# A change to a kernel

A Trainium2 kernel in raw Bass. Each change is traced through the code before it is run; then its result is given, and at the end why.

## The inputs

From the reference program:

~~~python
D_MODEL = 1024
BATCH = 1
SEQ = 1024
DEPTH = 1
DEC_BATCH = 1
DEC_SEQ = 64
PAST_LEN = 2048
CHUNK = 64
D_SSM = 512
SSM_GROUP = 16
N_GROUPS = D_SSM // SSM_GROUP
N_STATE = 64
N_HEADS = 8
N_KV_HEADS = 2
HEAD_DIM = 64
D_ATTN = N_HEADS * HEAD_DIM
KV_GROUP = N_HEADS // N_KV_HEADS
ROPE_DIM = HEAD_DIM // 4
ROPE_THETA = 500000.0
IDX_HEADS = 8
IDX_DIM = 64
TOPK_KEYS = 256
Q_BLOCK = 64
N_EXPERTS = 64
MOE_TOPK = 6
D_EXPERT = 256
D_SHARED = 256
ROUTED_SCALE = 2.5
MOE_BLOCK = 128
LN_EPS = 1e-5
ALPHA = (2 * DEPTH) ** 0.25
BETA = (8 * DEPTH) ** -0.25
IN_WIDTHS = (D_SSM, D_ATTN, N_KV_HEADS * HEAD_DIM, N_KV_HEADS * HEAD_DIM,
             IDX_HEADS * IDX_DIM, IDX_DIM, IDX_HEADS, 2 * D_MODEL)
IN_SPLITS = tuple(int(s) for s in np.cumsum(IN_WIDTHS)[:-1])
D_IN = sum(IN_WIDTHS)
kernel_name = "hybrid_s5_dsa_moe_stream_step"
~~~

The reference program's inputs, by name, type and shape:

~~~text
x_prompt: float32 [1, 1024, 1024]
x_sample: float32 [1, 64, 1024]
cache_k: float32 [1, 1, 2048, 2, 64]
cache_v: float32 [1, 1, 2048, 2, 64]
cache_idx_k: float32 [1, 1, 2048, 64]
state_ssm_re: float32 [1, 1, 32, 64]
state_ssm_im: float32 [1, 1, 32, 64]
w_in: float32 [1, 1024, 3912]
ssm_a_re: float32 [1, 32, 64]
ssm_a_im: float32 [1, 32, 64]
ssm_log_dt: float32 [1, 32]
ssm_b_re: float32 [1, 32, 64, 16]
ssm_b_im: float32 [1, 32, 64, 16]
ssm_c_re: float32 [1, 32, 16, 64]
ssm_c_im: float32 [1, 32, 16, 64]
ssm_d: float32 [1, 512]
w_glu: float32 [1, 512, 2048]
w_attn_proj: float32 [1, 512, 1024]
w_out: float32 [1, 1024, 1024]
ln1_g: float32 [1, 1024]
ln1_b: float32 [1, 1024]
w_router: float32 [1, 1024, 64]
router_bias: float32 [1, 64]
w_exp_gu: float32 [1, 64, 1024, 512]
w_exp_down: float32 [1, 64, 256, 1024]
w_sh_gu: float32 [1, 1024, 512]
w_sh_down: float32 [1, 256, 1024]
ln2_g: float32 [1, 1024]
ln2_b: float32 [1, 1024]
~~~

## The kernel

This version passes the check below. Parts that the changes do not touch are left out, as marked.

~~~python
from contextlib import ExitStack
import numpy as np
import concourse.bass as bass
from concourse import mybir
F32, I32, U32 = mybir.dt.float32, mybir.dt.int32, mybir.dt.uint32
ALU, ACT, AX = mybir.AluOpType, mybir.ActivationFunctionType, mybir.AxisListType
P = 128
DM = 1024
SEQ, DEC, PAST = 1024, 64, 2048
T = SEQ + DEC
NT = 9
DK = DM // P
# ... lines 13 to 20 left out
NE, MK, DE = 64, 6, 256
# ... lines 22 to 28 left out
NBP = NB_MAX + 2
# ... lines 30 to 45 left out
        self.fills, self.turn, self.at, self.counts, self.reader = [0] * 8, {}, {}, {}, [None] * 8
# ... lines 47 to 50 left out
        before = [self.reader[b] for b in range(first, first + n)]
        self.at[key] = (first, self.fills[first:first + n])
# ... lines 53 to 58 left out
def layer_program(nc, a, out):
    banks = Banks()
    with ExitStack() as ctx:
# ... lines 62 to 71 left out
        psum = ctx.enter_context(nc.psum_tensor("psum", [P, 8, 512], F32))
        arena = sb("arena", [P, 49792])
        def at(off, *shape):
            n = int(np.prod(shape))
            v = arena[:, off:off + n]
            if len(shape) == 1:
                return v
            names = "abcde"[:len(shape)]
            return v.rearrange(f"p ({' '.join(names)}) -> p {' '.join(names)}",
                               **{c: s for c, s in zip(names[1:], shape[1:])})
# ... lines 82 to 104 left out
        zi = at(44064, 2, 640)
        rel = at(45344, 4, 512)
        cikd = at(47392, 16, P)
        rtmp = at(49440, 4, 10, 8)
        y2 = at(32928, BL, DS)
        y2s = at(37024, BL, DS)
        yT = at(41120, 4, T)
        y64 = at(45472, DS)
        wgs = at(R, 2, 16, P)
        sg = at(R + 4096, 4, 384)
        w_q = at(34816, DK, 768)
        qT = at(41088, 4, T)
        zq = at(45440, 2, 768)
        kT = at(R, NKV, KEYS)
        v_tm = at(30400, 25, P)
        kdup = at(33600, 2, 256)
        ckd = at(46976, 4, 256)
        pr = [at(34816 + 2 * SEQ * j, 2, SEQ) for j in range(3)]
        pr_s = [at(8704, 2, PAST + DEC), at(34816, 2, PAST + DEC)]
        pT = at(33600, 2, 512)
        zeros = at(48512, 512)
        aT = at(45440, 4, T)
        wap = at(8704, 2, 12, P)
        sga = at(8704 + 3072, 4, 384)
        w_o = at(R, DK, DM)
        xre = at(47104, 2, DM)
        x1 = at(34816, NT, DM)
        ln1 = at(44032, 2, DM)
        w_sg = at(8704, DK, 2 * DE)
        w_sd = at(32320, 2, DM)
        w_r = at(12800, DK, NE)
        hsh = at(13312, 2, DE)
        hst = at(48000, 4, P)
        gcol = sb("gcol", [P, 2])
        sb64 = sb("sb64", [P, NE])
        gsum = sb("gsum", [P, 2])
        hshT = at(13824, 2, DE)
        rk = at(14336, NT, NE)
        cnt = at(14912, 4, NE)
        oh = at(49152, MK, NE)
        oh2 = at(34368, MK, NE)
        ewg = [at(15424, DK, 2 * DE), at(21568, DK, 2 * DE)]
        ewd = [at(15424 + 4096, 2, DM), at(21568 + 4096, 2, DM)]
# ... lines 148 to 155 stand in the diff
        ident = sb("ident", [P, P])
        tri = sb("tri", [P, P])
        ones = sb("ones", [P, P])
        iota64 = sb("iota64", [P, P])
        rope = sb("rope", [P, NT, 2, 8])
        pst = sb("pst", [P, P])
        ldt = sb("ldt", [P, 2])
        carry = sb("carry", [1, 1])
        par = sb("par", [P, 5, GP])
        sm = sb("sm", [P, 16, GP])
        pw = sb("pw", [P, 2, 9, GP])
        a8 = sb("a8", [P, 2, 2, GP])
        sct = sb("sct", [P, 2, 2, GP])
        dsk = sb("dsk", [GC, NG])
        iws = sb("iws", [P, NT, 8])
        best = sb("best", [P, 8])
        mx = sb("mx", [P, 2, 2, 8])
        mx1 = sb("mx1", [P, 2])
        nbias = sb("nbias", [P, 2, 2])
        rsum = sb("rsum", [P, 2, 2])
        rinv = sb("rinv", [P, 4, 2])
        stats = sb("stats", [P, 2, 6])
        mv = sb("mv", [P, 2])
        lst = sb("lst", [P, 4])
        rsc = sb("rsc", [P, 2, NE])
        rbias = sb("rbias", [P, NE])
        v8 = sb("v8", [P, 8])
        i8 = sb("i8", [P, 8], U32)
        idx = sb("idx", [P, NT, 8])
        gate = sb("gate", [P, NT, 8])
        sel = sb("sel", [P, 2, NE])
        cum = sb("cum", [P, NE])
        slot = sb("slot", [P, NT, 8])
        slot_i = sb("slot_i", [P, NT, 8], I32)
        sblk = sb("sblk", [P, NT, 8])
        sin_ = sb("sin_", [P, NT, 8])
        tokid = sb("tokid", [P, NT])
        tab = sb("tab", [P, 2, NBP])
        tid = [sb(f"tid{u}", [P, 1], I32) for u in range(2)]
        bexp = sb("bexp", [P, 4])
        bexp_i = sb("bexp_i", [P, 1], I32)
        brow = sb("brow", [1, P], I32)
        npair = sb("npair", [1, 8])
# ... lines 199 to 203 left out
        def s(name):
            if name not in S:
                S[name] = sem(name)
            return S[name]
# ... lines 208 to 257 left out
        def _(pe):
# ... lines 259 to 265 left out
            mm, tr = pe.matmul, pe.transpose
            pe.wait_ge(s("constants"), 8)
            for i in range(NT):
                r = rows(i)
                pe.wait_ge(s(x_part(i)), 16)
                for half in range(2):
                    b = claim(("x", i, half), "xT_ready")
                    for q in range(4):
                        k = 4 * half + q
                        last = tr(psum[:, b, q * P:q * P + r], xin[i][0:r, k::DK], ident[0:r, 0:r])
# ... lines 276 to 278 left out
            filled(tr(psum[:, b, 0:80], pst[0:80, :], ident[0:80, 0:80]), "par")
            pe.wait_ge(s("xT_ready"), 2 * NT)
            pe.wait_ge(s("w_u_loaded"), 16)
            for t in range(BL):
                if t == 4:
                    pe.wait_ge(s("c_loaded"), 16 * 32)
                    b = claim("c", "c_turned")
                    for n in range(4):
                        last = tr(psum[:, b, n * P:(n + 1) * P], cst[:, n // 2, n % 2, :], ident[:])
                    filled(last, "c")
                b = claim(("u", t), "u2_ready")
                for k in range(DK):
                    last = mm(psum[:, b, :], xT[:, k, t:SEQ:BL], w_u[:, k, :], start=k == 0, stop=k == DK - 1)
                filled(last, ("u", t))
            b = claim("u_s", "u64_ready")
            for k in range(DK):
                last = mm(psum[0:DEC, b, :], xT[:, k, SEQ:T], w_u[:, k, :], start=k == 0, stop=k == DK - 1)
            filled(last, "u_s")
            pe.wait_ge(s("u2_ready"), BL)
            for q4 in range(8):
                b = claim(("ut", q4), "uT_ready")
                for q in range(4):
                    g = 4 * q4 + q
                    last = tr(psum[:, b, q * P:(q + 1) * P], u2[:, g, :, :].rearrange("p t c -> p (t c)"), ident[:])
# ... lines 303 to 305 left out
            for g in range(NG):
                last = tr(psum[:, b, g * NJS:(g + 1) * NJS],
                          u2s[0:NJS, g, :, :].rearrange("p t c -> p (t c)"), ident[0:NJS, 0:NJS])
            filled(last, "uts")
            pe.wait_ge(s("s5_operators"), 2)
            for q4 in range(8):
                b = claim(("bt", q4), "bopT_ready")
                for q in range(4):
                    n = 4 * q4 + q
                    last = tr(psum[:, b, q * P:(q + 1) * P],
                              ba[:, n // GP, n % GP, :, :].rearrange("p t c -> p (t c)"), ident[:])
# ... lines 317 to 319 left out
            for gp in range(GP):
                b = claim(("b", gp), "b_ready")
                for part_ in range(2):
                    for e in range(2):
                        last = mm(psum[e * 64:(e + 1) * 64, b, part_ * UC:(part_ + 1) * UC],
# ... lines 325 to 328 left out
            for q4 in range(4):
                for e in range(2):
                    claim(("k", q4, e), "k_ready")
                for q in range(4):
                    for e in range(2):
                        b, _ = banks.at["k", q4, e]
                        for part_ in range(2):
                            last = mm(psum[0:GC, b, q * P:(q + 1) * P], bbar[e * 64:(e + 1) * 64, part_, 4 * q4 + q, :],
# ... lines 337 to 340 left out
            def z_index(i):
# ... lines 342 to 344 left out
                for key, c0, n in (("iq", 0, 512), ("ik", 512, 72)):
                    b = claim((key, i), "zi_ready", i + 1)
                    for k in range(DK):
                        last = mm(psum[0:r, b, 0:n], xT[:, k, tok(i)], w_i[:, k, c0:c0 + n],
                                  start=k == 0, stop=k == DK - 1)
                    filled(last, (key, i))
            def turn_index(i):
# ... lines 352 to 354 left out
                filled(tr(psum[:, b, 0:r], zi[0:r, i % 2, 512:640], ident[0:r, 0:r]), ("ikT", i))
                if i in CHOOSING:
                    b = claim(("iqT", i), "iqT_ready")
                    for q in range(4):
                        last = tr(psum[:, b, q * P:q * P + r], zi[0:r, i % 2, q * P:(q + 1) * P], ident[0:r, 0:r])
                    filled(last, ("iqT", i))
            def scores(i):
# ... lines 362 to 366 left out
                for _, c0, n in score_keys(i):
                    for h in range(NH):
                        b = claim(("s", i, c0, h), "rel_ready")
                        e = h % 2
                        filled(mm(psum[0:r, b, 0:n],
# ... lines 372 to 374 left out
            for i in range(NT):
# ... lines 376 to 380 left out
                if i == 7:
                    pe.wait_ge(s("cik_loaded"), 32)
                    for q4 in range(4):
                        b = claim(("cik", q4), "cik_ready")
                        for q in range(4):
                            last = tr(psum[:, b, q * P:(q + 1) * P], cikd[:, 4 * q4 + q, :], ident[:])
# ... lines 387 to 391 left out
            for sample in (1, 0):
                r, j0 = (NJS, NJ + 1) if sample else (NJ, 0)
                o = lambda gp, e: psum[0:r, banks.at["y", sample, gp // 4, e][0], gp % 4 * P:(gp % 4 + 1) * P]
                for gp in range(GP):
                    for e in range(2):
                        if gp % 4 == 0:
                            claim(("y", sample, gp // 4, e), "y2s_ready" if sample else "y_ready")
                        mm(o(gp, e), uT[:, 2 * gp + e, j0:j0 + r], m_op[:, 2 * gp + e, :], start=gp % 4 == 0,
                           stop=False)
                pe.wait_ge(s("state_ready"), 2 - sample)
                for gp in range(GP):
                    for part_ in range(2):
                        for e in range(2):
                            last = mm(o(gp, e), hp[e * 64:(e + 1) * 64, j0:j0 + r, part_, gp],
# ... lines 406 to 411 left out
            for q in range(4):
                last = tr(psum[0:GP, b, q * P:(q + 1) * P], hp[:, (NJ, HC - 1)[q // 2], q % 2, :], ident[:])
            filled(last, "hst")
            for t in range(BL):
                b = claim(("yt", t), "yT_ready")
                for q in range(4):
                    last = tr(psum[:, b, q * P:(q + 1) * P], y2[:, t, q * P:(q + 1) * P], ident[:])
# ... lines 419 to 421 left out
            for q in range(4):
                last = tr(psum[:, b, q * DEC:(q + 1) * DEC], y64[0:DEC, q * P:(q + 1) * P], ident[0:DEC, 0:DEC])
            filled(last, "yts")
            for d in range(DK):
                pe.wait_ge(s(f"wgs_loaded{d % 2}"), 48 * (d // 2 + 1))
                for c, (t0, n) in enumerate(TOK_CHUNKS):
                    for key, w0, src, nk in (("gs", 0, xT, DK), ("glu", 12, yT, 4), ("val", 8, yT, 4)):
# ... lines 429 to 431 left out
                        for k in range(nk):
                            last = mm(psum[:, b, 0:n], wgs[:, d % 2, w0 + k, :], src[:, k, t0:t0 + n],
                                      start=k == 0, stop=k == nk - 1)
                        filled(last, (key, d, c))
            def z_qkv(i):
# ... lines 437 to 439 left out
                for key, c0, n in (("q", 0, 512), ("kv", 512, 256)):
                    b = claim((key, i), "zq_ready", i + 1)
                    for k in range(DK):
                        last = mm(psum[0:r, b, 0:n], xT[:, k, tok(i)], w_q[:, k, c0:c0 + n],
                                  start=k == 0, stop=k == DK - 1)
                    filled(last, (key, i))
            def turn_qkv(i):
# ... lines 447 to 449 left out
                for q in range(4):
                    last = tr(psum[:, b, q * P:q * P + r], zq[0:r, i % 2, q * P:(q + 1) * P], ident[0:r, 0:r])
                filled(last, ("qT", i))
                b = claim(("kT", i), "qT_ready")
                for q in range(2):
                    last = tr(psum[:, b, q * P:q * P + r], kdup[0:r, i % 2, q * P:(q + 1) * P], ident[0:r, 0:r])
                filled(last, ("kT", i))
            def turn_cached(j):
                pe.wait_ge(s(f"ck_loaded{j % 4}"), 32 * (j // 4 + 1))
                b = claim(("ck", j), "ckT_ready")
                for q in range(2):
                    last = tr(psum[:, b, q * P:(q + 1) * P], ckd[:, j % 4, q * P:(q + 1) * P], ident[:])
# ... lines 462 to 470 left out
            def logits(n):
# ... lines 472 to 477 left out
                for c0, m in split(keys(i)[1], 512):
                    for e in range(2):
                        b = claim(("l", n, c0, e), "masked", pool=LOGITS)
                        k0 = keys(i)[0] + c0
                        filled(mm(psum[0:r, b, 0:m], qT[e * 64:(e + 1) * 64, hp_, tok(i)],
                                  kT[e * 64:(e + 1) * 64, hp_ // 2, k0:k0 + m], start=True, stop=True),
                               ("l", n, c0, e))
            def turn_probs(n, q):
# ... lines 486 to 491 left out
                for c in range(gn):
                    k0, w = key_tiles(i)[g0 + c]
                    for e in range(2):
                        last = tr(psum[0:w, b, (2 * c + e) * P:(2 * c + e) * P + r], probs_at(n)[0:r, e, k0:k0 + w],
                                  ident[0:r, 0:r])
                filled(last, ("p", n, q))
            def values(n, q):
# ... lines 499 to 507 left out
                for c in range(gn):
                    k0, w = key_tiles(i)[g0 + c]
                    v0 = k0 // P + (8 if i == NT - 1 else 0)
                    for e in range(2):
                        o = psum[e * 64:(e + 1) * 64, b, (n % 2) * P:(n % 2) * P + r]
                        last = mm(o, v_tm[0:w, v0, (hp_ // 2) * HD:(hp_ // 2 + 1) * HD],
# ... lines 514 to 516 left out
            def sums(n):
                r, b = rows(ATT[n][0]), banks.at[("o", n // 2)][0]
                pe.wait_ge(s("rinv_ready"), n + 1)
                for e in range(2):
                    last = mm(psum[e * 64:(e + 1) * 64, b, (2 + n % 2) * P:(2 + n % 2) * P + r],
                              rinv[0:r, n % 4, e:e + 1].broadcast_to([r, HD]), ident[0:r, 0:r],
# ... lines 523 to 542 left out
            def gate_attention(steps):
                for d, c in steps:
# ... lines 545 to 547 left out
                    for key, w0, src, nk in (("ga", 0, xT, DK), ("ao", 8, aT, 4)):
# ... lines 549 to 551 left out
                        for k in range(nk):
                            last = mm(psum[:, b, 0:n], wap[:, w % 2, w0 + k, :], src[:, k, t0:t0 + n],
# ... lines 554 to 560 left out
            def project(i):
                r = rows(i)
                claim(("wo", i), "res_ready", n=2, pool=SIX)
                for j in range(2):
                    for k in range(DK):
                        last = mm(psum[0:r, banks.at[("wo", i)][0] + j, :], g1[:, k, tok(i)],
                                  w_o[:, k, j * 512:(j + 1) * 512], start=k == 0, stop=k == DK - 1)
                    filled(last, ("wo", i), j)
            def turn_x1(i):
                r = rows(i)
                pe.wait_ge(s("x1_ready"), i + 1)
                for half in range(2):
                    b = claim(("x1", i, half), "x1T_ready", pool=SIX)
                    for q in range(4):
                        last = tr(psum[:, b, q * P:q * P + r], x1[0:r, i, 4 * half + q::DK], ident[0:r, 0:r])
                    filled(last, ("x1", i, half))
            def project_x1(i, key, w, n, reader):
                r = rows(i)
                b = claim((key, i), reader, pool=SIX)
                for k in range(DK):
                    last = mm(psum[0:r, b, 0:n], x1T[:, k, tok(i)], w[:, k, :], start=k == 0, stop=k == DK - 1)
                filled(last, (key, i))
            def rank(i):
# ... lines 584 to 586 left out
                if i > 0:
                    pe.wait_ge(s("cum_ready"), i)
                    mm(psum[0:r, b, 0:NE], ones[:, 0:r], cum[:], start=True, stop=False)
                filled(mm(psum[0:r, b, 0:NE], tri[0:r, 0:r], sel[0:r, i % 2, :], start=i == 0, stop=True), ("rk", i))
            def turn_hidden(i):
# ... lines 592 to 594 left out
                for k in range(2):
                    last = tr(psum[:, b, k * P:k * P + r], hsh[0:r, i % 2, k::2], ident[0:r, 0:r])
                filled(last, ("ht", i))
            def shared_down(i):
# ... lines 599 to 601 left out
                for j in range(2):
                    for k in range(2):
                        last = mm(psum[0:r, banks.at[("sd", i)][0] + j, :], hshT[:, i % 2, k * P:k * P + r],
# ... lines 605 to 608 left out
            def shared_up(i):
                b = claim(("sg", i), "hsh_ready", pool=(6 + i,) if i < 2 else SIX)
                for k in range(DK):
                    last = mm(psum[0:rows(i), b, 0:2 * DE], x1T[:, k, tok(i)], w_sg[:, k, :],
# ... lines 613 to 615 left out
                if i < NT:
                    project(i)
                else:
                    shared_up(i - NT)
                if 0 <= i - 1 < NT:
                    turn_x1(i - 1)
                if 0 <= i - 2 < NT:
                    rank(i - 2)
                if 0 <= i - 1 < NT:
                    pe.wait_ge(s("x1T_ready"), 2 * i)
                    if i == 1:
                        pe.wait_ge(s("w_s_loaded"), 64)
                    project_x1(i - 1, "r", w_r, NE, "rsc_ready")
            for i in range(NT + 1):
                if 2 <= i < NT:
                    shared_up(i)
                if i == 0:
                    pe.wait_ge(s("cum_ready"), NT)
                    b = claim("cnt", "blocks_planned", 1, pool=SIX)
                    filled(mm(psum[:, b, 0:NE], ones[:], cum[:], start=True, stop=True), "cnt")
                else:
                    turn_hidden(i - 1)
                    for m in planned_in(i - 1):
                        if m == 0:
                            claim("tab", "tab_ready", pool=(6,))
                        r, o = rows(m // MK), onehot[:, m % 12, :]
                        pe.wait_ge(s("onehot_ready"), m + 1)
                        pe.wait_ge(s("token_ready"), m + 1)
                        last = mm(psum[:, banks.at["tab"][0], 0:2 * NBP], o[0:r, 0:P], o[0:r, P:P + 2 * NBP],
                                  start=m == 0, stop=m == NT * MK - 1)
                        if m < NT * MK - 1:
                            last.then_inc(s("onehot_used"), 1)
                        else:
                            filled(last, "tab")
                    shared_down(i - 1)
            pe.wait_ge(s("blocks_planned"), 2)
            last_pair = pe.value_load(npair_i[0:1, 1:2], min_val=NE // 2 - 1, max_val=NBP // 2 - 1)
            def turn_rows(u, loads):
                pe.wait_ge(s(f"xg_loaded{u}"), loads)
                for half in range(2):
                    for q in range(4):
                        last = tr(psum[:, half, q * P:(q + 1) * P], xg[u][:, 4 * half + q::DK], ident[:])
                    last.then_inc(s(f"xg_turned{half}"), 1)
# ... lines 659 to 695 stand in the diff
            def ld(dst, src, name, small=False):
                sp.dma_start(dst, src, allow_slow_non_contiguous=small).then_inc(s(name), 16)
            def load_x(a0, a1):
                if a0 == NT - 1:
                    ld(xin[a0][0:DEC, :], a["x_sample"][0], x_part(a0))
                else:
                    ld(at(32928 + a0 * DM, a1 - a0, DM),
                       a["x_prompt"][0, a0 * P:a1 * P, :].rearrange("(t p) f -> p t f", p=P), x_part(a0))
            w_in = a["w_in"][0]
            w_glu = a["w_glu"][0]
            by_chunk = lambda w: w.rearrange("(p k) f -> p k f", k=DK)
            load_x(*X_PARTS[0])
            load_x(*X_PARTS[1])
            flat = lambda ap: ap.rearrange("(q e) n -> q (e n)", e=2)
            for q, name in enumerate(("ssm_a_re", "ssm_a_im")):
                ld(pst[q * GP:(q + 1) * GP, :], flat(a[name][0]), "params_loaded")
            for q, name in enumerate(("state_ssm_re", "state_ssm_im")):
                ld(pst[(q + 2) * GP:(q + 3) * GP, :], flat(a[name][0, 0]), "params_loaded")
            ld(ldt[64:80, :], a["ssm_log_dt"][0].rearrange("(q e) -> q e", e=2), "params_loaded")
            for part_ in X_PARTS[2:]:
                load_x(*part_)
            ld(w_u, by_chunk(w_in[:, 0:DS]), "w_u_loaded")
            for q, name in enumerate(("ssm_b_re", "ssm_b_im")):
                ld(braw[:, q, :, :], a[name][0].rearrange("(q e) n c -> (e n) q c", e=2), "b_loaded")
            for q, name in enumerate(("ssm_c_re", "ssm_c_im")):
                for half in range(2):
                    for g8 in range(8):
                        g = 16 * half + 2 * g8
                        ld(cst[g8 * GC:(g8 + 1) * GC, q, half, :].rearrange("c (e n) -> c e n", e=2),
                           a[name][0, g:g + 2].rearrange("e c n -> c e n"), "c_loaded")
            ld(dsk[:], a["ssm_d"][0].rearrange("(g c) -> c g", c=GC), "d_loaded", small=True)
            ld(rope[:], a["rope_table"].rearrange("(t p) a f -> p t a f", p=P), "rope_loaded")
            sp.wait_ge(s("u64_ready"), 1)
            for t in range(BL):
                ld(u2s[0:NJS, :, t, :], u64[t:DEC:BL, :].rearrange("p (g c) -> p g c", c=GC), "u2s_ready")
            sp.wait_ge(s("uT_ready"), 9)
            ld(w_i, by_chunk(w_in[:, 1280:1864]), "w_i_loaded")
            sp.wait_ge(s("s5_operators"), 4)
            ld(kpad_d.rearrange("g c (l o) -> c g l o", o=GC), kpad, "kpad_stored")
            sp.wait_ge(s("kpad_stored"), 16)
            for t in range(BL):
                ld(m_op[t * GC:(t + 1) * GC, :, :],
                   kpad_d.rearrange("g c l -> c g l")[:, :, (7 - t) * GC:(7 - t) * GC + P], "m_loaded")
# ... lines 739 to 793 left out
                    await_bank(sp, ("ao", d0, 2 if before == "late" else 1))
                ld(wap[:, w % 2, 0:8, :], by_chunk(w_in[:, 2888 + d * P:2888 + (d + 1) * P]), f"wap_loaded{w % 2}")
                ld(wap[:, w % 2, 8:12, :], w_ap[:, d * P:(d + 1) * P].rearrange("(k p) f -> p k f", p=P),
                   f"wap_loaded{w % 2}")
            sp.wait_ge(s("masked"), 2 * sum(len(split(keys(ATT[n][0])[1], 512)) for n in PROMPT))
            for w in range(DK):
                load_wap(w)
            name, value = moved[len(ATT) - 2, len(key_groups(NT - 1)) - 1]
            sp.wait_ge(s(name), value)
            load_wap(DK)
            load_wap(DK + 1)
            sp.wait_ge(s("aT_ready"), len(ATT) // 2)
            ld(w_o, a["w_out"][0].rearrange("(k p) f -> p k f", p=P), "w_o_loaded")
            sp.wait_ge(s("v_stored"), 16 * NT)
            ld(w_sd, a["w_sh_down"][0].rearrange("(p k) f -> p k f", k=2), "w_s_loaded")
            for w in range(DK + 2, 2 * DK):
                load_wap(w)
            def load_xre(i):
                if i >= 2:
                    sp.wait_ge(s("normed"), i - 1)
                src = a["x_prompt"][0, tok(i), :] if i < NT - 1 else a["x_sample"][0]
                ld(xre[0:rows(i), i % 2, :], src, f"xre_loaded{i % 2}")
            sp.wait_ge(s("mixed_ready"), 3 * DK)
            load_xre(0)
            load_xre(1)
            for q, name in enumerate(("ln1_g", "ln1_b")):
                ld(ln1[:, q, :], a[name].broadcast_to([P, DM]), "ln1_loaded")
            ld(w_sg, by_chunk(a["w_sh_gu"][0]), "w_s_loaded")
            ld(w_r, by_chunk(a["w_router"][0]), "w_s_loaded")
            ld(rbias[:], a["router_bias"].broadcast_to([P, NE]), "w_s_loaded")
            for i in range(NT):
                if i >= 2:
                    load_xre(i)
                sp.wait_ge(s("x1_ready"), i + 1)
                ld(x1_d[tok(i), :], x1[0:rows(i), i, :], "x1_stored")
            sp.wait_ge(s("blocks_planned"), 3)
            ld(blk_d, bexp_i[:], "blk_stored")
            sp.wait_ge(s("blk_stored"), 16)
            ld(brow[:], blk_d.rearrange("p a -> a p"), "blk_stored")
            sp.wait_ge(s("blk_stored"), 32)
            sp.wait_ge(s("blocks_planned"), 2)
            last_pair = sp.value_load(npair_i[0:1, 1:2], min_val=NE // 2 - 1, max_val=NBP // 2 - 1)
            def expert(n):
                return sp.value_load(brow[0:1, bass.ds(n, 1)], min_val=0, max_val=NE - 1)
# ... lines 838 to 844 stand in the diff
                load_gu(e, u)
                load_dn(e, u)
            sp.wait_ge(s("egu_full"), 1)
            load_gu(expert(2), 0)
            with sp.Fori(0, last_pair) as ip:
                for u in range(2):
                    n = ip * 2 + u
                    e, after = expert(n + 2), expert(n + 3)
                    sp.wait_ge(s("egu_full"), n + 2)
                    load_gu(after, 1 - u)
                    sp.wait_ge(s("edn_full1"), n + 1)
                    load_dn(e, u)
            for q, name in enumerate(("ln2_g", "ln2_b")):
                ld(ln2[:, q, :], a[name].broadcast_to([P, DM]), "ln2_loaded")
            sp.wait_ge(s("ewg_loaded0"), last_pair * 16 + 32)
            for u in range(2):
                sp.wait_ge(s(f"y_stored{u}"), last_pair * 16 + 32)
            sp.nop().then_inc(s("slots_done"), 1)
            for i in range(NT):
                sp.wait_ge(s("out_ready"), i + 1)
                ld(out["y_p"][0, tok(i), :] if i < NT - 1 else out["y_s"][0], x1[0:rows(i), i, :], "out_stored")
            sp.wait_ge(s("out_stored"), 16 * NT)
            sp.wait_ge(s("v_stored"), 16 * NT)
            sp.wait_ge(s("k_stored0"), 16 * 5)
            sp.wait_ge(s("k_stored1"), 16 * 4)
            sp.wait_ge(s("ik_stored0"), 16 * 5)
            sp.wait_ge(s("ik_stored1"), 16 * 4)
            sp.wait_ge(s("h_stored"), 64)
        @block.gpsimd
        def _(pool):
            steps = [0]
            def step(ins):
                steps[0] += 1
                ins.then_inc(pool_step, 1)
                pool.wait_ge(pool_step, steps[0])
            tt = pool.tensor_tensor
            step(pool.memset(ident[:], 0.0))
            pool.affine_select(out=ident[:], in_=ident[:], compare_op=ALU.not_equal, fill=1.0, base=0,
                               pattern=[[-1, P]], channel_multiplier=1).then_inc(s("constants"), 1)
            step(pool.memset(tri[:], 0.0))
            pool.affine_select(out=tri[:], in_=tri[:], compare_op=ALU.is_ge, fill=1.0, base=0,
                               pattern=[[-1, P]], channel_multiplier=1).then_inc(s("constants"), 1)
            pool.memset(ones[:], 1.0).then_inc(s("constants"), 1)
            pool.iota(iota64[:], [[1, P]], base=0, channel_multiplier=0,
# ... lines 889 to 969 left out
            def gather(u):
                pool.indirect_dma_start(xg[u], None, x1_d,
                                        bass.IndirectOffsetOnAxis(ap=tid[u][:, 0:1], axis=0)
# ... lines 973 to 980 left out
            last_pair = pool.value_load(npair_i[0:1, 1:2], min_val=NE // 2 - 1, max_val=NBP // 2 - 1)
            with pool.Fori(0, last_pair) as ip:
                for u in range(2):
                    n = ip * 2 + u
# ... lines 985 to 990 left out
            for i in range(NT + 1):
                for k in range(MK if i < NT else 0):
# ... lines 993 to 995 left out
                    pool.indirect_dma_start(part[0:rows(i), m % 8, :], None, slots_d,
                                            bass.IndirectOffsetOnAxis(ap=slot_i[0:rows(i), i, k:k + 1], axis=0)
# ... lines 998 to 1004 left out
        def _(act):
            def f(dst, src, fn=ACT.Copy, **kw):
                return act.activation(dst, src, fn, **kw)
# ... lines 1008 to 1019 left out
            f(sm[:, 5, :], sm[:, 2, :], ACT.Sin, scale=0.5).then_inc(s("trig_ready"), 1)
# ... lines 1021 to 1041 left out
            def take_zi(i):
# ... lines 1043 to 1052 left out
                f(iws[0:r, i, :], bank(("ik", i))[0:r, 64:72], scale=8 ** -0.5).then_inc(s("zi_ready"), 1)
# ... lines 1054 to 1059 left out
            def take_scores(i):
                r = rows(i)
                for _, c0, n in score_keys(i):
                    for h in range(NH):
# ... lines 1064 to 1066 left out
                        take(("s", i, c0, h), rel[0:r, m % 4, 0:n], bank(("s", i, c0, h))[0:r, 0:n], "rel_ready",
                             ACT.Relu, scale=HD ** -0.5)
# ... lines 1069 to 1133 left out
            def soften(n, e):
# ... lines 1135 to 1138 left out
                f(p, p, ACT.Exp, bias=nbias[0:r, n % 2, e:e + 1], scale=HD ** -0.5,
# ... lines 1140 to 1153 left out
                    if m >= 4:
                        act.wait_ge(s("mixed_ready"), m - 3)
                    take(("ga", d, c), sga[:, m % 4, 0:n], bank(("ga", d, c))[:, 0:n], "sga_ready", ACT.Sigmoid)
            attend(PROMPT)
            gate_attention(EARLY)
            attend(SAMPLE)
            gate_attention(LATE)
            def norm(i):
                r = rows(i)
                act.wait_ge(s("var_ready"), i + 1)
                f(lst[0:r, 1:2], lst[0:r, 0:1], ACT.Sqrt).then_inc(s("std_ready"), 1)
                act.wait_ge(s("rstd_ready"), i + 1)
                f(x1[0:r, i, :], xre[0:r, i % 2, :], ACT.Identity, bias=lst[0:r, 3:4],
                  scale=lst[0:r, 2:3]).then_inc(s("normed"), 1)
            def after_norm(i):
                r = rows(i)
                if i >= 2:
                    act.wait_ge(s("sel_ready"), i - 1)
                take(("r", i), rsc[0:r, i % 2, :], bank(("r", i))[0:r, 0:NE], "rsc_ready", ACT.Sigmoid)
            for i in range(NT + 2):
                if 0 <= i - 1 < NT:
                    for half in range(2):
                        key = ("x1", i - 1, half)
                        take(key, x1T[:, 4 * half:4 * half + 4, tok(i - 1)], quad(key, rows(i - 1)), "x1T_ready")
                if i < NT:
                    norm(i)
                if 0 <= i - 1 < NT:
                    after_norm(i - 1)
            for i in range(NT + 1):
                if i < NT:
                    await_bank(act, ("sg", i))
                    if i >= 2:
                        await_bank(act, ("ht", i - 2))
                    f(hsh[0:rows(i), i % 2, :], bank(("sg", i))[0:rows(i), 0:DE], ACT.Silu
                      ).then_inc(s("silu_ready"), 1)
                if i > 0:
                    r = rows(i - 1)
                    take(("ht", i - 1), hshT[:, (i - 1) % 2, :].rearrange("p (k n) -> p k n", k=2)[:, :, 0:r],
                         quad(("ht", i - 1), r)[:, 0:2, :], "hshT_ready")
            act.wait_ge(s("blocks_planned"), 2)
            last_pair = act.value_load(npair_i[0:1, 1:2], min_val=NE // 2 - 1, max_val=NBP // 2 - 1)
            def half_rows(u, blocks):
                act.wait_ge(s("xg_turned0"), blocks)
# ... lines 1197 to 1213 stand in the diff
                act.dma_start(slots_d[(NBP - 1) * P:NBP * P, u * P:(u + 1) * P], ident[:]
                              ).then_inc(s(f"y_stored{u}"), 16)
# ... lines 1216 to 1236 stand in the diff
                f(lst[0:r, 1:2], lst[0:r, 0:1], ACT.Sqrt).then_inc(s("std_ready"), 1)
                act.wait_ge(s("rstd_ready"), NT + i + 1)
                f(x1[0:r, i, :], x1[0:r, i, :], ACT.Identity, bias=lst[0:r, 3:4],
                  scale=lst[0:r, 2:3]).then_inc(s("normed"), 1)
        @block.vector
        def _(dve):
            steps = [0]
            def step(ins):
                steps[0] += 1
                ins.then_inc(dve_step, 1)
                dve.wait_ge(dve_step, steps[0])
            tt, ts, stt = dve.tensor_tensor, dve.tensor_scalar, dve.scalar_tensor_tensor
            dve.wait_ge(s("params_loaded"), 16 * 5)
            dve.tensor_copy(pst[64:80, :].rearrange("q (e n) -> q e n", e=2),
                            ldt[64:80, :].unsqueeze(2).broadcast_to([GP, 2, NS])).then_inc(s("param_rows"), 1)
            ar, ai = par[:, 0, :], par[:, 1, :]
            dve.wait_ge(s("par_ready"), 1)
            dve.wait_ge(s("trig_ready"), 1)
            tt(sm[:, 1, :], sm[:, 0, :], ar, ALU.mult)
            step(tt(sm[:, 6, :], sm[:, 0, :], ai, ALU.mult))
            step(ts(sm[:, 7, :], sm[:, 6, :], 1.0 / TWO_PI, ROUND, ALU.mult, ALU.add))
            step(ts(sm[:, 7, :], sm[:, 7, :], ROUND, None, ALU.subtract))
            step(stt(sm[:, 8, :], sm[:, 7, :], -6.28125, sm[:, 6, :], ALU.mult, ALU.add))
            step(stt(sm[:, 8, :], sm[:, 7, :], -0.0019350051879882812, sm[:, 8, :], ALU.mult, ALU.add))
            step(stt(sm[:, 8, :], sm[:, 7, :], -(TWO_PI - 6.28125 - 0.0019350051879882812), sm[:, 8, :],
                     ALU.mult, ALU.add))
            ts(sm[:, 2, :], sm[:, 8, :], 3.1415925, -3.1415925, ALU.min, ALU.max).then_inc(s("angle_ready"), 1)
            tt(sm[:, 9, :], ar, ar, ALU.mult)
            step(tt(sm[:, 10, :], ai, ai, ALU.mult))
            step(tt(sm[:, 9, :], sm[:, 9, :], sm[:, 10, :], ALU.add))
            step(dve.reciprocal(sm[:, 10, :], sm[:, 9, :]))
            dve.memset(pw[:, 0, 0, :], 1.0)
            dve.memset(pw[:, 1, 0, :], 0.0)
            dve.wait_ge(s("trig_ready"), 2)
            step(tt(sm[:, 11, :], sm[:, 5, :], sm[:, 5, :], ALU.mult))
            step(ts(sm[:, 11, :], sm[:, 11, :], -2.0, 1.0, ALU.mult, ALU.add))
            tt(pw[:, 0, 1, :], sm[:, 3, :], sm[:, 11, :], ALU.mult)
            step(tt(pw[:, 1, 1, :], sm[:, 3, :], sm[:, 4, :], ALU.mult))
            step(ts(sm[:, 12, :], pw[:, 0, 1, :], -1.0, None, ALU.add))
            tt(sm[:, 13, :], sm[:, 12, :], ar, ALU.mult)
            tt(sm[:, 14, :], pw[:, 1, 1, :], ai, ALU.mult)
            tt(sm[:, 15, :], pw[:, 1, 1, :], ar, ALU.mult)
            step(tt(sm[:, 6, :], sm[:, 12, :], ai, ALU.mult))
# ... lines 1280 to 1334 left out
            step(tt(skip, ident[0:GC, 0:GC].unsqueeze(1).broadcast_to([GC, NG, GC]),
# ... lines 1336 to 1397 left out
            def mask(n):
# ... lines 1399 to 1402 left out
                for q, (c0, w) in enumerate(chunks):
                    for e in range(2):
                        key = ("l", n, c0, e)
                        await_bank(dve, key)
                        dve.tensor_tensor_reduce(out=p[0:r, e, c0:c0 + w], in0=bank(key)[0:r, 0:w],
                                                 in1=mk[0:r, MASK_AT[i] + c0:MASK_AT[i] + c0 + w], scale=1.0,
# ... lines 1409 to 1516 left out
            def gate_shared(i):
# ... lines 1518 to 1521 left out
                tt(h, h, bank(("sg", i))[0:r, DE:2 * DE], ALU.mult).then_inc(s("hsh_ready"), 1)
# ... lines 1523 to 1564 left out
                step(tt(rk[0:r, i, :], rk[0:r, i, :], base_[0:r, :], ALU.add))
                expert_match(i)
                step(tt(oh2[0:r], oh[0:r], rk[0:r, i, :].unsqueeze(1).broadcast_to([r, MK, NE]), ALU.mult))
                step(dve.reduce_sum(slot[0:r, i, 0:MK], oh2[0:r], AX.X))
            def block_and_place():
                dve.tensor_copy(slot_i[:], slot[:])
                step(ts(sblk[:], slot[:], -63.5, 1.0 / P, ALU.add, ALU.mult))
                step(ts(sblk[:], sblk[:], ROUND, None, ALU.add))
                step(ts(sblk[:], sblk[:], -ROUND, None, ALU.add))
                stt(sin_[:], sblk[:], -float(P), slot[:], ALU.mult, ALU.add).then_inc(s("slots_ready"), 1)
                dve.wait_ge(s("slots_ready"), 1)
            def list_rows(u, column):
                ts(tid[u][:], column, 1.0, None, ALU.mult).then_inc(s("tid_ready"), 1)
            dve.wait_ge(s("x1_stored"), 16 * NT)
            for i in range(NT + 1):
                if i < NT:
                    gate_shared(i)
                if i == NT - 1:
                    await_bank(dve, "tab")
                    dve.tensor_copy(tab[:].rearrange("p a b -> p (a b)"), bank("tab")[:, 0:2 * NBP]
                                    ).then_inc(s("tab_ready"), 1)
                    dve.wait_ge(s("tab_ready"), 1)
                    list_rows(0, tab[:, 0, 0:1])
                    list_rows(1, tab[:, 0, 1:2])
                if i > 0:
                    add_shared(i - 1)
                if i < 3:
                    for j in range(3 * i, 3 * i + 3):
                        slots(j)
                if i == 2:
                    block_and_place()
                for m in planned_in(i):
                    r, k = rows(m // MK), m % MK
                    if m >= 12:
                        dve.wait_ge(s("onehot_used"), m - 11)
                    o = onehot[0:r, m % 12, :]
                    ts(o[:, 0:P], iota64[0:r, :], sin_[0:r, m // MK, k:k + 1], None, ALU.is_equal)
                    ts(o[:, P + NBP:], iota64[0:r, 0:NBP], sblk[0:r, m // MK, k:k + 1],
                       gate[0:r, m // MK, k:k + 1], ALU.is_equal, ALU.mult).then_inc(s("onehot_ready"), 1)
            dve.wait_ge(s("base_ready"), NT)
            last_pair = dve.value_load(npair_i[0:1, 1:2], min_val=NE // 2 - 1, max_val=NBP // 2 - 1)
            def half_rows(u, blocks):
                dve.wait_ge(s("xg_turned1"), blocks)
                dve.tensor_copy(xgT[u][:, 4:8, :], psum[:, 1, :].rearrange("p (q n) -> p q n", q=4)
# ... lines 1609 to 1622 stand in the diff
            half_rows(1, 2)
            with dve.Fori(0, last_pair) as ip:
                for u in range(2):
                    n = ip * 2 + u
                    list_rows(1 - u, tab[:, 0, bass.ds(n + 3, 1)])
                    gate_up(1 - u, n + 2)
                    half_rows(u, n + 3)
                    half_y(u, n, n + 1, ip * 16 + 16)
            gate_up(1, last_pair * 2 + 2)
            half_y(0, last_pair * 2, last_pair * 2 + 1, last_pair * 16 + 16)
            half_y(1, last_pair * 2 + 1, last_pair * 2 + 2, last_pair * 16 + 16)
            for i in range(NT):
                r = rows(i)
                x = x1[0:r, i, :]
                for k in range(MK):
                    m = i * MK + k
                    dve.wait_ge(s(f"part_loaded{m % 8}"), 16 * (m // 8 + 1))
                    tt(x, x, part[0:r, m % 8, :], ALU.add).then_inc(s("part_used"), 1)
                    dve.wait_ge(s("part_used"), m + 1)
                statistics(x, r, NT + i)
_INS = ["x_prompt", "x_sample", "cache_k", "cache_v", "cache_idx_k", "state_ssm_re", "state_ssm_im",
        "w_in", "ssm_a_re", "ssm_a_im", "ssm_log_dt", "ssm_b_re", "ssm_b_im", "ssm_c_re", "ssm_c_im", "ssm_d",
        "w_glu", "w_attn_proj", "w_out", "ln1_g", "ln1_b", "w_router", "router_bias",
        "w_exp_gu", "w_exp_down", "w_sh_gu", "w_sh_down", "ln2_g", "ln2_b"]
_OUTS = [("y_p", (1, SEQ, DM)), ("y_s", (1, DEC, DM)),
         ("k_p", (1, 1, SEQ, NKV, HD)), ("v_p", (1, 1, SEQ, NKV, HD)), ("ik_p", (1, 1, SEQ, HD)),
         ("hre_p", (1, 1, NG, NS)), ("him_p", (1, 1, NG, NS)),
         ("k_s", (1, 1, DEC, NKV, HD)), ("v_s", (1, 1, DEC, NKV, HD)), ("ik_s", (1, 1, DEC, HD)),
         ("hre_s", (1, 1, NG, NS)), ("him_s", (1, 1, NG, NS))]
def rope_table():
    pos = np.zeros(NT * P, np.float32)
    pos[:SEQ] = np.arange(SEQ)
    pos[SEQ:T] = PAST + np.arange(DEC)
    inv = np.float32(500000.0) ** (-np.arange(8, dtype=np.float32) * np.float32(2.0) / np.float32(16.0))
    ang = (pos[:, None] * inv.astype(np.float32)).astype(np.float32)
    return np.stack([np.cos(ang), np.sin(ang)], axis=1).astype(np.float32)
def kernel(**inputs):
    import concourse.bacc as _bacc
    from concourse.bass_utils import run_bass_kernel_spmd as _run
    nc = _bacc.Bacc("TRN2", target_bir_lowering=False, num_devices=1)
    arrays, a, out = {}, {}, {}
    for name in _INS:
        x = np.ascontiguousarray(inputs[name])
# ... lines 1666 to 1674 left out
~~~

## The check

Each version is built for the chip and then run in the instruction-level simulator with its race detector on. The run must end, and the outputs must be finite and agree with the reference within bounds. A version can fail by a data race, a semaphore race, a deadlock, NaN or inf, wrong values, a read of memory that it has not written, or a refusal by the build. The simulator fills memory that was never written with NaN and refuses most reads of bytes that still belong to an earlier tile. The race detector takes semaphore waits and drains, with what follows from them, as order. Queue order serves between TensorE's matmuls and transposes, except in the row-tile case below; on another engine it does not order a compute instruction's write after an earlier compute instruction's read, whatever the distance. It also counts as data races, when nothing orders them, two engines on one PSUM bank and 32-partition quadrant, reads included; two matmuls from different row tiles of one tiling mode into one bank and quadrant; and two Pool instructions in which different Q7 cores both read or both write the same 16 partitions, the cores being counted from each operand's start partition. A wait on an engine's compute instruction covers its earlier compute instructions. Most reads of SBUF or PSUM bytes last written under another tensor's name are refused, padding included.

## Change 1, to the kernel above

~~~diff
--- before.py
+++ after.py
@@ -148,8 +148,8 @@
         xg = [at(0, DM), at(1024, DM)]
         xgT = [at(2048, DK, P), at(3072, DK, P)]
         yb = [at(4096, DM), at(5120, DM)]
-        eh = at(6144, 4, DE)
-        ehT = [at(7168, 2, P), at(7424, 2, P)]
+        eh = at(6144, 2, DE)
+        ehT = [at(7168, 2 * P), at(7424, 2 * P)]
         onehot = at(27712, 12, P + 2 * NBP)
         part = at(15424, 8, DM)
         ln2 = at(10752, 2, DM)
@@ -659,37 +659,31 @@
             def gate_and_up(u, blocks, loads):
                 pe.wait_ge(s("xgT_ready"), blocks * 2)
                 pe.wait_ge(s(f"ewg_loaded{u}"), loads)
-                for k in range(DK):
-                    last = mm(psum[:, 2, :], xgT[u][:, k, :], ewg[u][:, k, :], start=k == 0, stop=k == DK - 1)
+                for f in range(4):
+                    for k in range(DK):
+                        last = mm(psum[:, 2 + u, f * P:(f + 1) * P], ewg[u][:, k, f * P:(f + 1) * P], xgT[u][:, k, :],
+                                  start=k == 0, stop=k == DK - 1)
                 last.then_inc(s("egu_full"), 1)
-            def turn_eh(u, blocks):
+            def down(u, blocks, loads):
                 pe.wait_ge(s("eh_ready"), blocks)
-                for k in range(2):
-                    last = tr(psum[:, 3, k * P:(k + 1) * P], eh[:, 2 + u, k::2], ident[:])
-                last.then_inc(s("eh_turned"), 1)
-            def down(u, blocks, loads):
-                pe.wait_ge(s("ehT_ready"), blocks)
                 pe.wait_ge(s(f"ewd_loaded{u}"), loads)
                 for j in range(2):
                     for k in range(2):
-                        last = mm(psum[:, 4 + 2 * u + j, :], ehT[u][:, k, :], ewd[u][:, k, j * 512:(j + 1) * 512],
+                        last = mm(psum[:, 4 + 2 * u + j, :], ehT[u][:, k * P:(k + 1) * P], ewd[u][:, k, j * 512:(j + 1) * 512],
                                   start=k == 0, stop=k == 1)
                     last.then_inc(s(f"edn_full{j}"), 1)
             pe.wait_ge(s("base_ready"), NT)
             turn_rows(0, 16)
             gate_and_up(0, 1, 16)
             turn_rows(1, 16)
-            turn_eh(0, 1)
             with pe.Fori(0, last_pair) as ip:
                 for u in range(2):
                     n = ip * 2 + u
                     gate_and_up(1 - u, n + 2, ip * 16 + 16 + 16 * u)
                     turn_rows(u, ip * 16 + 32)
                     down(u, n + 1, ip * 16 + 16)
-                    turn_eh(1 - u, n + 2)
             gate_and_up(1, last_pair * 2 + 2, last_pair * 16 + 16)
             down(0, last_pair * 2 + 1, last_pair * 16 + 16)
-            turn_eh(1, last_pair * 2 + 2)
             down(1, last_pair * 2 + 2, last_pair * 16 + 16)
         @block.sync
         def _(sp):
@@ -838,7 +832,7 @@
             def load_gu(e, u):
                 ld(ewg[u], a["w_exp_gu"][0, bass.ds(e, 1)].rearrange("a (p k) f -> (a p) k f", k=DK), f"ewg_loaded{u}")
             def load_dn(e, u):
-                ld(ewd[u], a["w_exp_down"][0, bass.ds(e, 1)].rearrange("a (p k) f -> (a p) k f", k=2),
+                ld(ewd[u], a["w_exp_down"][0, bass.ds(e, 1)].rearrange("a (k p) f -> (a p) k f", k=2),
                    f"ewd_loaded{u}")
             for u in range(2):
                 e = expert(u)
@@ -1197,17 +1191,14 @@
                 f(xgT[u][:, 0:4, :], psum[:, 0, :].rearrange("p (q n) -> p q n", q=4)).then_inc(s("xgT_ready"), 1)
             def silu(u, blocks):
                 act.wait_ge(s("egu_full"), blocks)
-                f(eh[:, u, :], psum[:, 2, 0:DE], ACT.Silu).then_inc(s("esilu_ready"), 1)
-            def take_eh(u, blocks):
-                act.wait_ge(s("eh_turned"), blocks)
-                f(ehT[u], psum[:, 3, 0:2 * P].rearrange("p (k n) -> p k n", k=2)).then_inc(s("ehT_ready"), 1)
+                f(eh[:, u, :], psum[:, 2 + u, 0:DE], ACT.Silu).then_inc(s("esilu_ready"), 1)
             def half_y(u, blocks):
                 act.wait_ge(s("gcol_ready"), blocks)
                 act.wait_ge(s("edn_full0"), blocks)
                 f(yb[u][:, 0:512], psum[:, 4 + 2 * u, :], ACT.Copy,
-                  scale=gcol[:, u:u + 1]).then_inc(s("y_half"), 1)
-            def store_y(u, n):
-                act.wait_ge(s("y_half"), (n + 1) * 2)
+                  scale=gcol[:, u:u + 1]).then_inc(s(f"y_half{u}"), 1)
+            def store_y(u, n, pairs):
+                act.wait_ge(s(f"y_half{u}"), pairs * 2)
                 act.dma_start(slots_d[bass.ds(n * P, P), :], yb[u]).then_inc(s(f"y_stored{u}"), 16)
             act.wait_ge(s("tab_ready"), 1)
             for u in range(2):
@@ -1216,21 +1207,18 @@
             half_rows(0, 1)
             silu(0, 1)
             half_rows(1, 2)
-            take_eh(0, 1)
             with act.Fori(0, last_pair) as ip:
                 for u in range(2):
                     n = ip * 2 + u
                     silu(1 - u, n + 2)
                     half_rows(u, n + 3)
                     half_y(u, n + 1)
-                    take_eh(1 - u, n + 2)
-                    store_y(u, n)
+                    store_y(u, n, ip + 1)
             silu(1, last_pair * 2 + 2)
             half_y(0, last_pair * 2 + 1)
-            take_eh(1, last_pair * 2 + 2)
-            store_y(0, last_pair * 2)
+            store_y(0, last_pair * 2, last_pair + 1)
             half_y(1, last_pair * 2 + 2)
-            store_y(1, last_pair * 2 + 1)
+            store_y(1, last_pair * 2 + 1, last_pair + 1)
             for i in range(NT):
                 r = rows(i)
                 act.wait_ge(s("var_ready"), NT + i + 1)
@@ -1609,14 +1597,14 @@
                                 ).then_inc(s("xgT_ready"), 1)
             def gate_up(u, blocks):
                 dve.wait_ge(s("esilu_ready"), blocks)
-                tt(eh[:, 2 + u, :], eh[:, u, :], psum[:, 2, DE:2 * DE], ALU.mult).then_inc(s("eh_ready"), 1)
+                tt(ehT[u], eh[:, u, :], psum[:, 2 + u, DE:2 * DE], ALU.mult).then_inc(s("eh_ready"), 1)
             def half_y(u, n, blocks, stores):
                 dve.wait_ge(s(f"y_stored{u}"), stores)
                 ts(gcol[:, u:u + 1], tab[:, 1, bass.ds(n, 1)], 1.0, None, ALU.mult).then_inc(s("gcol_ready"), 1)
                 dve.wait_ge(s("gcol_ready"), blocks)
                 dve.wait_ge(s("edn_full1"), blocks)
                 ts(yb[u][:, 512:1024], psum[:, 5 + 2 * u, :], gcol[:, u:u + 1], None,
-                   ALU.mult).then_inc(s("y_half"), 1)
+                   ALU.mult).then_inc(s(f"y_half{u}"), 1)
             half_rows(0, 1)
             list_rows(0, tab[:, 0, 2:3])
             gate_up(0, 1)
~~~

### Trace

1. The diff by hunk.
 - Views: `eh` shrinks to `at(6144, 2, DE)`; `ehT[u]` becomes flat, 256 columns at 7168 and 7424.
 - PE: `gate_and_up` issues 4×8 matmuls with weights as the stationary operand into bank `2 + u`. `turn_eh` is removed. `down` waits on `eh_ready` instead of `ehT_ready`.
 - SP: `load_dn` reads the hidden rows as `(k p)` instead of `(p k)`.
 - ACT: `silu` reads bank `2 + u`; `take_eh` is removed; `y_half` splits into `y_half0` and `y_half1`; `store_y` takes `pairs`.
 - DVE: `gate_up` writes `ehT[u]` from bank `2 + u`; `half_y` increments `y_half{u}`.

2. Are the values still right? `turn_rows` takes `xg[u][:, 4 * half + q::DK]`, so `xgT[p, k, token]` is feature 8p+k. `load_gu` uses `(p k)`, so `ewg[p, k, :]` is also feature 8p+k. With lhsT `ewg[u][:, k, f*P:(f+1)*P]` (128×128) and rhs `xgT[u][:, k, :]` (128×128), output partition p, columns f·128 onward, holds hidden unit f·128+p for each token. Gate units fill columns 0 to 255 and up units 256 to 511. The product pairs gate f=0 with up f=2 and gate f=1 with up f=3, so `ehT[u][p, k*P + token]` is hidden k·128+p. `down` contracts it with `ewd[u][:, k, :]`, now row k·128+p. The layouts match, and the output has tokens on partitions, as `gcol` needs.

3. Does the new `"a (k p) f -> (a p) k f"` hold? Sizes are a=1, k=2, p=128. The a stride is 262144 elements, while 128 steps of p cover 131072, so the merged axis is regular only because a has size 1. With one value of a, addresses are exactly p·1024 + k·131072. The destination is `[P, 2, DM]`, and each run is contiguous. How the builder merges a size-one axis is not printed; the access itself is well formed.

4. Do four groups in one bank spoil each other? The Trainium skill's PSUM page says `first_mm` clears written-bits over the bank and quadrants, not data. Group f finishes all eight k before f+1 starts, and the column ranges are disjoint. Nothing accumulates into group 0 after group 1's start. The four groups fill all 512 columns of one bank. This closes.

5. Banks 2 and 3, first use. Block 1 writes bank 2 after `xgT_ready` 2, and block 2 writes bank 3 after `xgT_ready` 4. Each pair of increments comes one from ACT and one from DVE: ACT cannot supply a second early, since its next `half_rows` needs the next PE turn, issued after PE's wait. Both engines' earlier reads of banks 2 and 3 precede those increments in their programs. Prior tenants are therefore covered.

6. Banks 2 and 3, reuse. Trip n=0: PE runs `gate_and_up(1,2)`, `turn_rows(0)`, then `down(0,1)` waiting `eh_ready` 1. Trip n=1: `gate_and_up(0,3)` rewrites bank 2. `eh_ready` 1 follows DVE's read, which follows `esilu_ready` 1, ACT's read. Then `down(1,2)` waits 2 before n=2 rewrites bank 3. In the epilogue, `gate_and_up(1, 2L+2)` follows the loop's last `down(1, 2L)`, which waited 2L. Ordered throughout.

7. With `take_eh` gone, does anything stop `down(0,3)` from overwriting bank 4 while ACT's `half_y(0,1)` reads it? `down(0,3)` waits `eh_ready` 3, from DVE `gate_up(0,3)`, which waits `esilu_ready` 3, from ACT `silu(0,3)` in trip n=1. ACT's trip n=0 already contained `half_y(0,1)`. DVE's read of bank 5 is in its own trip n=0, before `gate_up(0,3)`. Banks 6 and 7 follow the same pattern one block later. In the epilogue, `silu(1,2L+2)` follows ACT's `half_y(1,2L)`, and `gate_up(1,2L+2)` follows DVE's. Transitive waits carry the removed edge.

8. SBUF reuse. `eh[:,0,:]` is rewritten by `silu(0,3)` after `egu_full` 3; PE reached that after waiting `eh_ready` 1, so DVE has read block 1. `ehT[0]` is rewritten by `gate_up(0,3)` after `esilu_ready` 3, hence after `egu_full` 3, raised by matmuls behind `down(0,1)`; the skill's TensorE page says MATMULs complete in program order. Earlier contents of 7168 to 7680 were used before the PE work behind `egu_full` 1. DVE writes all 256 columns before `down` reads them, in the same `arena` tensor. `gate_up` has one PSUM and one SBUF input, and its output is SBUF.

9. `y_half{u}`. For `store_y(0, 0, 1)` the wait is 2: one ACT and one DVE increment. Can DVE's second come early? Its block 3 `half_y` waits `y_stored0` 32, which needs this very store (the ident store supplied 16, already awaited at block 1). ACT's second is behind its own wait. Middle trip, block 3: 4. Last: `(last_pair + 1) * 2`, after exactly last_pair+1 increments per engine. `yb[0]` and `gcol` reuse also rest on `y_stored0` and `gcol_ready`.

10. Progress. n=0: PE block 2 needs `xgT_ready` 4, supplied by both prologues. ACT and DVE then take `egu_full` 2, `esilu_ready` 2 and block 3's turn; `down(0,1)` has `eh_ready` 1 from the prologue; `half_y` and the store follow. No wait points forward. SP's `egu_full` and `edn_full1` are still raised once per block, and the weight-load values 16, 32 and so on match the load counts. The pool loop's inner lines are left out; none is altered.

11. Removed counters `eh_turned` and `ehT_ready` have no remaining printed wait, and no printed wait uses the old `y_half`. Xg banks 0 and 1 stay guarded by the `xgT_ready` wait in each `gate_and_up` ahead of the next turn.

12. The riskiest new access is `down` rewriting banks 4 to 7 without `ehT_ready`; DVE's wait on `esilu_ready` behind PE's `pe.wait_ge(s("eh_ready"), blocks)` closes it. The residual doubt is the merged size-one axis in `load_dn` and the unprinted pool lines. The forecast is that the version passes.

Verdict before the run: it passes the check (chance of passing: 87 in 100).

### Result

The version passed the check. It also gave the right result on a Trainium2 chip.

## Why change 1 passed

A near version failed with a semaphore race:

~~~text
SemaphoreRace: DVE (I-11673) increments semaphore 249:y_half from 135 to 136 and is not ordered after Activation (I-11985)'s wait for it >= 134, which can be met by Activation (I-8582) (incremented it to 133) and also by this update: on hardware the wait may pass after either.
~~~

From that version to this one:

~~~diff
--- before.py
+++ after.py
@@ -1197,7 +1197,7 @@
                 act.wait_ge(s("edn_full0"), blocks)
                 f(yb[u][:, 0:512], psum[:, 4 + 2 * u, :], ACT.Copy,
-                  scale=gcol[:, u:u + 1]).then_inc(s("y_half"), 1)
-            def store_y(u, n):
-                act.wait_ge(s("y_half"), (n + 1) * 2)
+                  scale=gcol[:, u:u + 1]).then_inc(s(f"y_half{u}"), 1)
+            def store_y(u, n, pairs):
+                act.wait_ge(s(f"y_half{u}"), pairs * 2)
                 act.dma_start(slots_d[bass.ds(n * P, P), :], yb[u]).then_inc(s(f"y_stored{u}"), 16)
             act.wait_ge(s("tab_ready"), 1)
@@ -1214,10 +1214,10 @@
                     half_rows(u, n + 3)
                     half_y(u, n + 1)
-                    store_y(u, n)
+                    store_y(u, n, ip + 1)
             silu(1, last_pair * 2 + 2)
             half_y(0, last_pair * 2 + 1)
-            store_y(0, last_pair * 2)
+            store_y(0, last_pair * 2, last_pair + 1)
             half_y(1, last_pair * 2 + 2)
-            store_y(1, last_pair * 2 + 1)
+            store_y(1, last_pair * 2 + 1, last_pair + 1)
             for i in range(NT):
                 r = rows(i)
@@ -1605,5 +1605,5 @@
                 dve.wait_ge(s("edn_full1"), blocks)
                 ts(yb[u][:, 512:1024], psum[:, 5 + 2 * u, :], gcol[:, u:u + 1], None,
-                   ALU.mult).then_inc(s("y_half"), 1)
+                   ALU.mult).then_inc(s(f"y_half{u}"), 1)
             half_rows(0, 1)
             list_rows(0, tab[:, 0, 2:3])
~~~

The risky place is the `y_half` count once `take_eh` is gone. In the kernel before the change, `down` for the next block waited for `ehT_ready`. ACT raised that after its own `half_y`, so DVE could not finish the next block's half before ACT's half of this one.

Now `down` waits only for `eh_ready`. In the epilogue DVE can therefore run one block ahead, and on a shared counter its two increments could stand in for ACT's missing one. `store_y` could then send a `yb[u]` whose left half is unfinished.

The near version's message shows this. Its wait for 134 is `(n + 1) * 2` at n = 66. DVE's update from 135 to 136, likely the half of block n = 67, is not ordered after that wait.

The lines that differ give each `u` its own counter, waited at `pairs * 2`. DVE's next increment on that counter stands behind `dve.wait_ge(s(f"y_stored{u}"), stores)`, so it needs the store itself. ACT's next one is issued after its own wait. The rule behind the message: no increment ordered neither after a wait nor after the increments it counts may be able to meet it.

The trace in hindsight. Step 9 decided it: it asks "Can DVE's second come early?" and closes on `y_stored0` at 32, which recounts correctly as 16 from the ident store plus 16 from the block's store. Steps 6 and 7 rightly carry the bank reuse through `eh_ready` and `esilu_ready`. Step 12 ranks the bank rewrites highest, while the near run failed on the counter; step 9 never says why one counter for both `u` would fail after `take_eh` goes. Step 8's claim on earlier contents of 7168 to 7680 and step 10's on the pool loop rest on left-out lines. The pass settles the merged axis in `load_dn` and the residual doubts for the simulator, and the correct chip result shows the layout right there.

To carry over. When a removed stage held one engine back, recheck every counter that two engines raise: confirm that the faster engine's next increment is ordered after the wait or after the increments it counts, by a per-buffer counter gated on that buffer's release or another wait.
